# A change to a kernel

A Trainium2 kernel in raw Bass. Each change is traced through the code before it is run; then its result is given, and at the end why.

## The inputs

From the reference program:

~~~python
D_MODEL = 1024
BATCH = 1
SEQ = 256
DEPTH = 2
MEM_LEN = 256
XA_HEADS = 4
XA_HEAD_DIM = D_MODEL // XA_HEADS
D_FF = 256 * ((8 * D_MODEL // 3 + 255) // 256)
BRANCH_W = D_MODEL // 2
S5_GROUP = 16
S5_GROUPS = BRANCH_W // S5_GROUP
S5_STATE = 64
LRU_HEADS = 8
LRU_HEAD_DIM = BRANCH_W // LRU_HEADS
LRU_CONV = 4
LRU_C = 8.0
RW_HEAD_DIM = 64
RW_HEADS = BRANCH_W // RW_HEAD_DIM
RW_DECAY_RANK = 64
RW_A_RANK = 64
RW_GATE_RANK = 128
RW_COLS = 3 * BRANCH_W + RW_DECAY_RANK + RW_A_RANK + RW_GATE_RANK
N_BRANCH = 3
IN_COLS = BRANCH_W + 2 * BRANCH_W + RW_COLS + N_BRANCH * D_MODEL
IN_SPLITS = [BRANCH_W, 2 * BRANCH_W, 3 * BRANCH_W, 3 * BRANCH_W + RW_COLS]
RW_SPLITS = [BRANCH_W, 2 * BRANCH_W, 3 * BRANCH_W, 3 * BRANCH_W + RW_DECAY_RANK,
             3 * BRANCH_W + RW_DECAY_RANK + RW_A_RANK]
ALPHA = (2 * DEPTH) ** 0.25
BETA = (8 * DEPTH) ** -0.25
LN_EPS = 1e-5
RW_GN_EPS = 64e-5
kernel_name = "hybrid_s5_rglru_rwkv7_deepnorm_trunk"
~~~

The reference program's inputs, by name, type and shape:

~~~text
x: float32 [1, 256, 1024]
mem: float32 [1, 256, 1024]
ffn1_wg: float32 [2, 1024, 2816]
ffn1_wu: float32 [2, 1024, 2816]
ffn1_wd: float32 [2, 2816, 1024]
ln1_g: float32 [2, 1024]
ln1_b: float32 [2, 1024]
w_in: float32 [2, 1024, 6400]
s5_lam_re: float32 [2, 32, 64]
s5_lam_im: float32 [2, 32, 64]
s5_log_dt: float32 [2, 32]
s5_b_re: float32 [2, 32, 64, 16]
s5_b_im: float32 [2, 32, 64, 16]
s5_c_re: float32 [2, 32, 16, 64]
s5_c_im: float32 [2, 32, 16, 64]
s5_d: float32 [2, 512]
s5_glu_w1: float32 [2, 512, 1024]
s5_glu_w2: float32 [2, 512, 1024]
lru_conv_w: float32 [2, 4, 512]
lru_conv_b: float32 [2, 512]
lru_wa: float32 [2, 8, 64, 64]
lru_ba: float32 [2, 512]
lru_wx: float32 [2, 8, 64, 64]
lru_bx: float32 [2, 512]
lru_lambda: float32 [2, 512]
lru_w_out: float32 [2, 512, 1024]
rw_mu: float32 [2, 1792]
rw_w0: float32 [2, 512]
rw_w_up: float32 [2, 64, 512]
rw_a0: float32 [2, 512]
rw_a_up: float32 [2, 64, 512]
rw_g_up: float32 [2, 128, 512]
rw_k_k: float32 [2, 512]
rw_k_a: float32 [2, 512]
rw_r_k: float32 [2, 8, 64]
rw_ln_g: float32 [2, 512]
rw_ln_b: float32 [2, 512]
rw_w_out: float32 [2, 512, 1024]
mix_w_out: float32 [2, 1024, 1024]
ln2_g: float32 [2, 1024]
ln2_b: float32 [2, 1024]
xa_wq: float32 [2, 1024, 1024]
xa_wkv: float32 [2, 1024, 2048]
xa_wo: float32 [2, 1024, 1024]
ln3_g: float32 [2, 1024]
ln3_b: float32 [2, 1024]
ffn2_wg: float32 [2, 1024, 2816]
ffn2_wu: float32 [2, 1024, 2816]
ffn2_wd: float32 [2, 2816, 1024]
ln4_g: float32 [2, 1024]
ln4_b: float32 [2, 1024]
~~~

## The kernel

This version passes the check below. Parts that the changes do not touch are left out, as marked.

~~~python
from contextlib import ExitStack
import concourse.bass as bass
import numpy as np
from concourse import mybir
ALU = mybir.AluOpType
ACT = mybir.ActivationFunctionType
AX = mybir.AxisListType
F32 = mybir.dt.float32
F32R = mybir.dt.float32r
P = 128
D = 1024
T = 256
M = 256
L = 2
F = 2816
W = 512
NF = F // P
ND = D // P
# ... lines 19 to 33 left out
SPLIT = 3
# ... lines 35 to 46 left out
ROWS_B = [(f"ln{n}_{x}", ND) for n in range(4) for x in "gb"]
# ... lines 48 to 51 left out
    at, where = start, {}
# ... lines 53 to 56 left out
CCOL, NCONST = columns(CONST)
# ... lines 58 to 82 left out
def ffn_items(i):
    out = []
    for j in range(NF // 2):
        out += [(f"g{i}", j), (f"u{i}", j)]
        if i == 0 and j == 8:
            out.append(("cT", 0))
        if i == 0 and j == 1:
            out.append(("rowsT", 0))
        if j >= 1:
            out.append((f"d{i}", j - 1))
    return out + [(f"d{i}", NF // 2 - 1)]
def plan():
    zs = [("z", j) for j in (0, 1, 6, 7, 8, 9, 10, 11, 12, 2, 3, 4, 5)]
    mid = [("gate", j) for j in range(4)] + [("w1", 0), ("w2", 0), ("w1", 1), ("w2", 1)]
    mid += [("gate", j) for j in range(4, 8)] + [("lru", 0), ("lru", 1)] + [("gate", j) for j in range(8, 12)]
    mid += [("memT", 0)] + [("k", j) for j in range(4)] + [("v", 0), ("rw", 0), ("rw", 1), ("v", 1)]
    mid += [("mix", j) for j in range(4)] + [("v", 2), ("v", 3)]
# ... lines 100 to 110 stand in the diff
POOL_LO = [("g0", 0, 0), ("g1", 0, 0), ("z", 0, 0)]
SPLIT_AT = {}
LO_AT = {}
for _n, _x in enumerate(PIECES * L):
    if _x[0] not in PLAIN:
        _who = "pool" if _x in POOL_LO else "dve"
        SPLIT_AT[_n] = len(SPLIT_AT)
        LO_AT[_n] = (_who, sum(w == _who for w, _ in LO_AT.values()))
SPLITS = list(SPLIT_AT)
ROTA = [(x, b) for x in PLAN for b in range(BANKS_OF.get(x[0], 0))]
ROTA_AT = {x: n for n, x in enumerate(ROTA)}
ZORD = [x[1] for x in PLAN if x[0] == "z"]
def trunk(nc, io, consts, out):
    with ExitStack() as ctx:
        cursor = [(nc.sbuf_base + 63) // 32 * 32]
        def sb(name, n, dtype=F32):
            t = nc.alloc_sbuf_tensor_at(name, [P, n], dtype, offset=cursor[0])
            cursor[0] += 4 * n
            return t, cursor[0] - 4 * n
        def rounded(name, place, at, *dims):
            n = 1
            for d in dims:
                n *= d
            return view(nc.alloc_sbuf_tensor_at(name, [P, n], F32R, offset=place + 4 * at), 0, *dims)
        per_layer, layer = {}, [0]
        def sem(name, n=None):
            s = nc.alloc_semaphore(name)
            per_layer[s.name] = n
            return s
        def at(s, n):
            return s, layer[0] * per_layer[s.name] + n
        raw, raw_at = sb("ring_raw", RAW * PIECE)
# ... lines 143 to 150 stand in the diff
        work, w_at = sb("work", 10240)
        cst, _ = sb("constants", (NCONST + 7) // 8 * 8)
        pcol, _ = sb("param_columns", 2 * P)
        small, _ = sb("small", 512)
        wgate, _ = sb("lru_gate_weights", 2 * NW * P)
        ups, _ = sb("up_weights", 2 * W)
        bT, _ = sb("s5_b", 2 * NW * P)
        cT, _ = sb("s5_c", 2 * NW * P)
        def view(region, at, *dims):
            n = 1
            for d in dims:
                n *= d
            v = region[:, at:at + n]
            if len(dims) == 1:
                return v
            names = "abcd"[:len(dims)]
            return v.rearrange(f"p ({' '.join(names)}) -> p {' '.join(names)}",
                               **{x: d for x, d in zip(names[1:], dims[1:])})
# ... lines 169 to 171 left out
        def ccol(k):
            a = CCOL["cols"][0]
            return cst[:, a + k:a + k + 1]
        HALF_PI, TINY, GNE, NEG_HALF, LNE, ONE, ZERO = (ccol(k) for k in range(7))
        ident = const("ident")
        def pc(name, k=0, n=1):
# ... lines 178 to 184 stand in the diff
        BK = view(reg_a, 4096, NW, NC, 2, C)
        attn_p = view(reg_a, 0, XH, NT, M)
        attn_pT = view(reg_a, 2048, XH, 2, T)
        oT = [rounded("oT_hi", a_at, 4096, ND, T), rounded("oT_lo", w_at, 8192, ND, T)]
        cosT = view(reg_r, 0, NS, H)
        sinT = view(reg_r, 2048, NS, H)
# ... lines 191 to 197 left out
        memT = [rounded("memT_hi", r_at, 0, ND, M), rounded("memT_lo", r_at, 2048, ND, M)]
        kmT = view(reg_r, 4096, ND, M)
# ... lines 200 to 233 left out
        sil = [view(work, 4096 + 512 * i, 512) for i in range(2)]
        htmp = [view(work, 5120 + 512 * i, 512) for i in range(2)]
        bt_tmp = [view(work, 8192 + 256 * i, NS, 16) for i in range(2)]
        c_tmp = [view(work, 8704 + 512 * i, NS, 32) for i in range(2)]
        xf = view(work, 6144, ND, T)
        qT = view(work, 4096, ND, T)
        merged_r = [rounded("merged_hi", w_at, 5120, ND, T), rounded("merged_lo", w_at, 7168, ND, T)]
# ... lines 241 to 264 left out
        u_, w_, w2_, pl = (small_cols(n, NW) for n in ("u", "w", "w2", "pl"))
# ... lines 266 to 270 left out
        banks = [ctx.enter_context(nc.psum_tensor(f"bank{b}", [P, 512], F32)) for b in range(4)]
        upper = ctx.enter_context(nc.psum_tensor("banks4to7", [P, 2048], F32))
# ... lines 273 to 279 left out
        def rota(kind, j, b=0):
            return ROTA_AT[((kind, j), b)] % 4
# ... lines 282 to 292 left out
        s_piece = sem("piece_multiplied", len(PIECES))
        s_hi = sem("weights_hi")
        s_lo = {"dve": sem("weights_lo_dve"), "pool": sem("weights_lo_pool")}
        s_hh = sem("hidden_hi", NF)
        s_hl = sem("hidden_lo", NF)
        s_xTp = sem("xT_lo_from_pool", 8)
        s_mh = sem("merged_hi", 4)
        s_ml = sem("merged_lo", 4)
        s_memTl = sem("memory_lo", 4)
        s_oh = sem("o_hi", 4)
        s_par = sem("parameters_loaded", 16 * N_PAR_DMA)
        s_raw = sem("s5_matrices_loaded", 16 * 13)
        s_lnw = sem("ln_weights_loaded", 128)
# ... lines 306 to 311 stand in the diff
        s_lnv = sem("ln_variance", 8)
        s_lnr = sem("ln_rstd", 8)
        s_lnb = sem("ln_bias", 4)
        s_lnc = sem("ln_second_tile_centred", 4)
        s_xha = sem("xT_hi_from_act", 8)
        s_xhd = sem("xT_hi_from_dve", 8)
# ... lines 318 to 408 left out
        s_sc = sem("scores", 4)
        s_mx = sem("score_max", 4)
        s_ex2 = sem("softmax_exp", 4)
        s_pn = sem("softmax_normalised", 4)
        s_pT = sem("p_turned", 4)
        s_pTe = sem("p_turned_evac", 4)
# ... lines 415 to 426 stand in the diff
                return s_bce, b + 1
            if kind == "bT":
                return s_bce, 2 + b + 1
            if kind == "k0":
                return s_bce, 7
            if kind == "s5o":
                return s_y5d, j + 1
            if kind == "memT":
# ... lines 435 to 439 left out
            if kind == "w2":
                return s_glu, 2 * j + b + 1
            if kind == "w1":
# ... lines 443 to 456 left out
        def source(l, kind, j, m):
            def rows(w, k0, nk, c0, n):
                part = w[l, bass.ds(k0 * P, nk * P), bass.ds(c0, n)]
                return part.rearrange("(k p) n -> p k n", p=P), nk, n
            if kind in PLAIN:
                w = {"w1": "s5_glu_w1", "w2": "s5_glu_w2", "lru": "lru_w_out", "rw": "rw_w_out"}[kind]
# ... lines 463 to 466 left out
            if kind == "v":
                return rows(io["xa_wkv"], ND // 2 * m, ND // 2, D + 256 * j, 256)
            w, c0 = {"g0": ("ffn1_wg", 0), "u0": ("ffn1_wu", 0), "g1": ("ffn2_wg", 0), "u1": ("ffn2_wu", 0),
                     "z": ("w_in", 0), "gate": ("w_in", GATE0), "k": ("xa_wkv", 0),
                     "q": ("xa_wq", 0)}[kind]
            return rows(io[w], 0, ND, j * 256 + (c0 + P * m), P)
        def slot(ring, i, nk, cols):
            return ring[:, i * PIECE:i * PIECE + nk * cols].rearrange("p (k n) -> p k n", k=nk)
        def number(kind, j, m, l=None):
            return (layer[0] if l is None else l) * len(PIECES) + INDEX[(kind, j, m)]
# ... lines 477 to 482 left out
        def hi_flat(f):
            return ring_hi[:, (f % SPLIT) * PIECE:(f % SPLIT + 1) * PIECE]
        def split_index(kind, j, m=1, ahead=0, l=None, further=True):
            i = min(SPLIT_AT[number(kind, j, m, l)] + ahead, len(SPLITS) - 1)
# ... lines 487 to 491 left out
        def done_chunk(eng, kind, j):
            eng.wait_ge(*at(s_piece, INDEX[(kind, j, 1)] + 1))
# ... lines 494 to 496 left out
            def mark(self, ins, s):
                ins.then_inc(s, 1)
                self.n[s.name] = self.n.get(s.name, 0) + 1
                return self.n[s.name]
            def then(self, ins, s=None):
                s = s or self.chain
                self.eng.wait_ge(s, self.mark(ins, s))
        block = ctx.enter_context(nc.Block())
        @block.sync
        def _(sp):
# ... lines 507 to 509 left out
            def parameters(l):
# ... lines 511 to 515 left out
                for name, (r0, n) in PCOL_A.items():
                    if name == "log_dt":
                        a = io["s5_log_dt"][l].rearrange("(s g) -> s g", g=2)
                        out.append((dt_raw[r0:r0 + n, :], a, s_par))
# ... lines 520 to 523 left out
                    elif name == "conv_w":
# ... lines 525 to 527 left out
                    out.append((prow[r0:r0 + n, 0, :], a, s_par))
                for name, (r0, n) in PCOL_B.items():
                    a = io[f"ln{int(name[2]) + 1}_{name[-1]}"][l]
                    out.append((prow[r0 - P:r0 - P + n, 1, :], a.rearrange("(n c) -> n c", c=P), s_par))
                assert len(out) == N_PAR_DMA
                for par in range(2):
                    for g, name in enumerate(("lru_wa", "lru_wx")):
                        out.append((view(wgate, 512 * g, NW, P)[C * par:C * par + C, :, C * par:C * par + C],
                                    io[name][l].rearrange("(t h) i j -> h i t j", h=2)[par], s_raw))
                for g, name in enumerate(("s5_b_re", "s5_b_im")):
                    for h in range(2):
                        out.append((b_raw[g][64 * h:64 * h + 64],
                                    io[name][l].rearrange("(s h) q c -> h q s c", h=2)[h], s_raw))
                for g, name in enumerate(("s5_c_re", "s5_c_im")):
                    out.append((c_raw[g], io[name][l].rearrange("(t g) c q -> (g c) t q", t=NW), s_raw))
                out.append((ups[0:C, 0:W], io["rw_w_up"][l], s_raw))
                out.append((ups[C:P, 0:W], io["rw_a_up"][l], s_raw))
                out.append((ups[:, W:2 * W], io["rw_g_up"][l], s_raw))
                return out
            def piece(l, n):
                kind, j, m = PIECES[n]
                n += l * len(PIECES)
                if n >= RAW:
                    sp.wait_ge(s_piece, n - RAW + 1)
                src, nk, cols = source(l, kind, j, m)
                sp.dma_start(slot(raw, n % RAW, nk, cols), src).then_inc(s_w[n % RAW], 16)
            for l in range(L):
                params = parameters(l)
                if l == 0:
# ... lines 557 to 561 left out
                    for n in range(RAW, len(PIECES)):
                        piece(0, n)
                        for dst, src, s in params[:13 if n < RAW + 2 else 4]:
                            sp.dma_start(dst, src).then_inc(s, 16)
                        del params[:13 if n < RAW + 2 else 4]
                else:
                    for n in range(len(PIECES)):
                        piece(l, n)
                        for dst, src, s in params[4 * n:4 * n + 4]:
                            sp.dma_start(dst, src).then_inc(s, 16)
# ... lines 572 to 576 left out
        def _(pe):
            mm = nc.tensor.matmul
            def claim(kind, j, b=0):
                r = ROTA_AT[((kind, j), b)]
                if r >= 4:
                    pe.wait_ge(*at(*released(*ROTA[r - 4])))
                elif layer[0]:
                    s, v = released(*max((x for x in ROTA if ROTA_AT[x] % 4 == r), key=ROTA_AT.get))
                    pe.wait_ge(*at(s, v - per_layer[s.name]))
                return banks[r % 4]
            def take(kind, j, m):
                n = number(kind, j, m)
                who, i = LO_AT[n]
                pe.wait_ge(s_lo[who], i + 1)
                _, nk, cols = source(0, kind, j, m)
                return [slot(ring_hi, SPLIT_AT[n] % SPLIT, nk, cols), slot(ring_lo, n % RAW, nk, cols)]
            def mm3(o, a, b, first, last, **kw):
                mm(o, a[0], b[0], start=first, stop=False, **kw)
                mm(o, a[0], b[1], start=False, stop=False, **kw)
                return mm(o, a[1], b[0], start=False, stop=last, **kw)
            def half_chunk(kind, j, m, src, ready=None):
                if kind in PLAIN:
                    n = number(kind, j, m)
                    loaded(pe, n)
                    w, o = slot(raw, n % RAW, NW, 256), claim(kind, j, m)
                    for c in range(2):
# ... lines 603 to 608 stand in the diff
                    o = banks[rota(kind, j)]
                    w = take(kind, j, m)
                    for i, k in enumerate(range(ND) if kind == "k" else (4, 5, 0, 1, 6, 7, 2, 3)):
                        if ready is not None and i % 2 == 0:
                            ready(k // 2)
                        last = mm3(o[:, m * T:(m + 1) * T], [x[:, k, :] for x in w], [x[:, k, :] for x in src],
# ... lines 615 to 623 stand in the diff
                            if n is None:
                                pe.wait_ge(s_preA if k < 4 else s_preD, k // 2 % 2 + 1)
                            elif k < 4:
                                pe.wait_ge(*at(s_xha, 2 * n + k // 2 + 1))
# ... lines 628 to 635 stand in the diff
                            if n is None:
                                pe.wait_ge(s_preX, i // 2 + 1)
                            elif k < 4:
# ... lines 639 to 645 stand in the diff
                half_chunk(kind, j, 0, src, ready)
                half_chunk(kind, j, 1, src)
            def token_piece(kind, j, m, src, first):
                w = take(kind, j, m)
                for t in range(NT):
                    for h in range(2):
                        last = mm3(banks[4 + 2 * t + h][:, :], [x[:, held(kind, j) + m, t * P:(t + 1) * P] for x in src],
                                   [x[:, 0, 512 * h:512 * (h + 1)] for x in w], first and m == 0, False)
                last.then_inc(s_piece, 1)
            def by_token(kind, j, src, first, last_chunk):
                if last_chunk:
                    return token_last(kind, j, src)
                for m in range(2):
                    token_piece(kind, j, m, src, first)
            def token_last(kind, j, src):
                ws = [take(kind, j, m) for m in range(2)]
                for t in range(NT):
                    for h in range(2):
                        for m, w in enumerate(ws):
                            last = mm3(banks[4 + 2 * t + h][:, :], [x[:, held(kind, j) + m, t * P:(t + 1) * P] for x in src],
                                       [x[:, 0, 512 * h:512 * (h + 1)] for x in w], False, m == 1)
                            if t == 1 and h == 1:
                                last.then_inc(s_piece, 1)
                            elif m == 1:
                                last.then_inc(s_acc, 1)
            def ffn(i):
                for kind, j in ffn_items(i):
                    if kind[0] in "gu":
                        if kind == "g0" and j == 0 and layer[0] == 0:
                            first_chunk(kind, j, None)
                            pe.wait_ge(s_cst, 16)
                        elif kind[0] == "g" and j == 0:
                            first_chunk(kind, j, 2 if i else -1)
                        else:
                            by_channel(kind, j, xT)
                    elif kind == "cT":
                        turn_bc("cT", (0, 1))
                    elif kind == "rowsT":
                        o = claim("rowsT", 0)
# ... lines 685 to 689 left out
                    else:
                        if j == 0 and (i or layer[0]):
                            pe.wait_ge(*at(s_lny, 3 * NT * i))
                        pe.wait_ge(*at(s_hl, i * (NF // 2) + j + 1))
                        by_token(kind, j, hT, j == 0, j == NF // 2 - 1)
            def ln_turn(n, between=None):
# ... lines 696 to 700 left out
                for d in range(ND):
# ... lines 702 to 711 left out
            def turn_bc(kind, bs):
                for b in bs:
                    o, src = claim(kind, 0, b), (c_bd if kind == "cT" else b_bd)[b]
                    pe.wait_ge(*at(s_p3, b + 1 + (2 if kind == "bT" else 0)))
                    for t in range(NW):
                        last = nc.tensor.transpose(o[:, t * P:(t + 1) * P], src[:, t, :], ident)
                    last.then_inc(s_bcT, 1)
            def s5_k0():
                o = claim("k0", 0)
                for t in range(NW):
                    for i in range(2):
                        for q in range(4):
                            c = slice(32 * q, 32 * q + 32)
                            last = mm(o[c, 32 * t:32 * t + 32], b_bd[i][:, t, c], view(cT, 512 * i, NW, P)[:, t, c],
                                      start=(t == 0 and i == 0), stop=(i == 1), skip_group_check=True)
# ... lines 727 to 736 left out
            for i in range(15):
                mm(banks[1][:, 0:P], ident, ident, start=True, stop=True)
            for l in range(L):
                layer[0] = l
                ffn(0)
                turn_bc("bT", (0, 1))
                ln_turn(0, lambda: turn_bc("bT", (2, 3)))
                zq = list(ZORD)
                def z_chunk():
                    if len(zq) == len(ZORD):
                        first_chunk("z", zq.pop(0), 0)
                    else:
                        by_channel("z", zq.pop(0), xT)
                def s5_in(t):
# ... lines 751 to 756 left out
                    for i in range(2):
                        for j, w in enumerate((bT1, bT)):
                            for q in range(4):
                                r = slice(32 * q, 32 * q + 32)
                                last = mm(banks[4 + q][:, H * i:H * i + H], view(w, 512 * i, NW, P)[r, t, :],
# ... lines 762 to 764 left out
                def s5_out(t):
# ... lines 766 to 769 left out
                    o = claim("s5o", t)[:, 0:T].rearrange("p (j k) -> p j k", j=2)
                    def term(j, at_k, n, w, c, i, stop=False):
                        for q in range(4):
                            r = slice(32 * q, 32 * q + 32)
                            last = mm(o[r, j, at_k:at_k + n], w[:, t, r], s5n[t % 2][q % 2][:, c, q // 2, i, 0:n],
                                      start=False, stop=stop, skip_group_check=True)
                        return last
                    for q in range(4):
                        r = slice(32 * q, 32 * q + 32)
                        mm(o[r, 0, :], k0T[r, t, :], zu2[r, t, :, 0], start=True, stop=False, skip_group_check=True)
                    for j in range(2):
                        at_k, n = (1, H - 1) if j == 0 else (0, H)
                        cr, ci = (view((cT1, cT)[j], 512 * i, NW, P) for i in range(2))
# ... lines 783 to 945 left out
                for i in range(5):
# ... lines 947 to 955 left out
                    kind, j, src = fill[i]
# ... lines 957 to 975 left out
                for c in range(NC):
# ... lines 977 to 1009 left out
                    for h in range(8):
# ... lines 1011 to 1014 left out
                        last = mm(o, SV[:, c, h, :], G[:, 2 * q + par, C:P], start=(t == 0), stop=(c == 0),
                                  skip_group_check=True)
                    if c >= 1:
                        for h in range(8):
                            t, par = h // 2, h % 2
                            r = slice(C * par, C * par + C)
                            last = mm(banks[5 - par][r, 256 + t * C:256 + (t + 1) * C], S0[c % 2][r, t, :],
                                      AR[r, t, c, 1, :], start=False, stop=True, skip_group_check=True)
                    last.then_inc(s_y, 1)
                pe.wait_ge(*at(s_memld, 16))
                os = [claim("memT", 0, b) for b in range(4)]
                for b in range(4):
                    for d in (2 * b, 2 * b + 1):
                        for t in range(2):
                            last = nc.tensor.transpose(os[b][:, (d % 2) * M + t * P:(d % 2) * M + (t + 1) * P],
# ... lines 1030 to 1032 left out
                for h in range(2):
                    last = mm(banks[4 + h][:, :], const("heads"), yT[:, 2 * h:2 * h + 2, :], start=True, stop=True)
                last.then_inc(s_mean, 1)
                def memory_values(j):
                    o = claim("v", j)
                    for m in range(2):
                        w = take("v", j, m)
                        for t in range(2):
                            for k in range(ND // 2):
                                last = mm3(o[:, t * 256:(t + 1) * 256],
                                           [x[:, ND // 2 * m + k, t * P:(t + 1) * P] for x in memT],
                                           [x[:, k, :] for x in w], m == 0 and t == 0 and k == 0,
                                           m == 1 and k == ND // 2 - 1, skip_group_check=True)
                        last.then_inc(s_piece, 1)
                by_channel("k", 0, memT, lambda b: pe.wait_ge(*at(s_memTl, b + 1)))
                pe.wait_ge(*at(s_ysq, 1))
                for h in range(2):
                    last = mm(banks[6 + h][:, :], const("heads"), wk[1][:, 2 * h:2 * h + 2, :], start=True, stop=True)
                last.then_inc(s_var, 1)
                for j in range(1, 4):
                    by_channel("k", j, memT)
# ... lines 1054 to 1065 left out
                def scores(h):
# ... lines 1067 to 1069 left out
                    o = claim("attn", h)
                    for t in range(NT):
                        for d in range(2):
                            last = mm(o[:, t * M:(t + 1) * M], qT[:, 2 * h + d, t * P:(t + 1) * P],
                                      kmT[:, 2 * h + d, :], start=(d == 0), stop=(d == 1))
                    last.then_inc(s_sc, 1)
                def turn_p(h):
                    pe.wait_ge(*at(s_pn, h + 1))
                    for t in range(NT):
                        for m in range(2):
                            last = nc.tensor.transpose(banks[rota("attn", h)][:, m * T + t * P:m * T + (t + 1) * P],
                                                       attn_p[:, h, t, m * P:(m + 1) * P], ident)
                    last.then_inc(s_pT, 1)
                def values(h):
                    pe.wait_ge(*at(s_pTe, h + 1))
                    for d in range(2):
                        for m in range(2):
                            last = mm(banks[rota("attn", h)][:, d * T:(d + 1) * T], vm[:, m, (2 * h + d) * P:(2 * h + d + 1) * P],
# ... lines 1088 to 1090 left out
                by_channel("q", 1, xT)
                scores(0)
                by_channel("q", 2, xT)
                scores(1)
                by_channel("q", 3, xT)
# ... lines 1096 to 1121 left out
        def _(act):
            st = Steps(act, c_act)
            def f(o, i, func, **kw):
                return nc.scalar.activation(o, i, func, **kw)
            hi_at = [0]
            def hi_to(kind, j, m=1, ahead=0, l=None, further=True):
                while hi_at[0] <= split_index(kind, j, m, ahead, l, further):
                    i = hi_at[0]
                    if i >= SPLIT:
                        act.wait_ge(s_piece, SPLITS[i - SPLIT] + 1)
                    loaded(act, SPLITS[i])
                    st.mark(f(hi_flat(i), raw_flat(SPLITS[i]), ACT.Copy), s_hi)
                    hi_at[0] += 1
# ... lines 1135 to 1143 left out
            def ln(n):
                def affine(o, b):
                    for d in (2 * b, 2 * b + 1):
                        ins = f(o[:, d, :], bank(4 + b, 2, T)[:, d % 2, :], ACT.Identity, scale=pc(f"ln{n}_g", d),
                                bias=pc(f"ln{n}_b", d))
                    return ins
                for b in range(2):
                    act.wait_ge(*at(s_lnT, 5 * n + 4 + b))
                    st.mark(affine(xT[0], b), s_xha)
# ... lines 1153 to 1163 stand in the diff
                if j >= HELD:
                    done_chunk(act, f"d{i}", j - HELD)
                at_j = held("d", j)
                st.mark(f(hT[0][:, at_j:at_j + 2, :].rearrange("p a t -> p (a t)"), htmp[j % 2], ACT.Copy), s_hh)
            def rotation(q, *piece):
                act.wait_ge(*at(s_rot, 4 * q + 1))
# ... lines 1170 to 1174 left out
            for b in range(2):
                act.wait_ge(s_preT, 3 + b)
                f(xT[0][:, 2 * b:2 * b + 2, :], bank(4 + b, 2, T), ACT.Copy).then_inc(s_preA, 1)
            for l in range(L):
                layer[0] = l
# ... lines 1180 to 1192 left out
                def prep_evac(kind, bs):
                    for b in bs:
                        o = banks[rota(kind, 0, b)][:, :]
                        act.wait_ge(*at(s_bcT, b + 1 + (2 if kind == "bT" else 0)))
                        if kind == "bT":
                            ins = f(view(bT if b < 2 else bT1, 512 * (b % 2), 512), o, ACT.Copy)
                        else:
                            ins = f(view(cT, 512 * b, 512), o, ACT.Copy, scale=-1.0 if b else 1.0)
# ... lines 1201 to 1203 left out
                steps = {2: [prep1], 4: [prep2, prep3], 5: [lambda: rotation(0, "u0", 5, 0)],
                         7: [lambda: rotation(1, "u0", 7, 0)], 9: [lambda: prep_evac("cT", (0, 1))]}
                for j in range(NF // 2):
                    if j in steps:
                        hi_to("g0", j)
# ... lines 1209 to 1212 left out
                def ln_weights(n):
                    if n or layer[0]:
# ... lines 1215 to 1218 left out
                    for k, x in enumerate("gb"):
                        act.dma_start(lnbc[:, k, :], io[f"ln{n + 1}_{x}"][l].unsqueeze(0).to_broadcast([P, D]))\
# ... lines 1221 to 1224 left out
                prep_evac("bT", (0, 1))
# ... lines 1226 to 1228 left out
                prep_evac("bT", (2, 3))
# ... lines 1230 to 1234 left out
                for j in ZORD:
                    hi_to("z", j, ahead=1)
                    done_chunk(act, "z", j)
                    func = ACT.Gelu_apprx_tanh if j in (4, 5) else ACT.Copy
                    st.mark(f(dst[j], bank(rota("z", j), 2, T), func), s_z)
# ... lines 1240 to 1243 left out
                    if j == ZORD[0]:
                        act.wait_ge(*at(s_k0, 1))
                        st.mark(f(k0T.rearrange("p t c -> p (t c)"), banks[rota("k0", 0)][:, 0:P], ACT.Copy), s_bce)
# ... lines 1247 to 1254 left out
                def gate_evac(j):
                    done_chunk(act, "gate", j)
                    if j >= 4:
                        act.wait_ge(*at(s_m, j - 3))
                    st.mark(f(gates[:, 2 * (j % 4):2 * (j % 4) + 2, :], bank(rota("gate", j), 2, T), ACT.Sigmoid),
# ... lines 1260 to 1280 left out
                def glu_sigmoid(j):
                    for b in range(2):
                        act.wait_ge(*at(s_piece, INDEX[("w2", j, b)] + 1))
                        if j:
                            act.wait_ge(*at(s_m, b + 1))
                        st.mark(f(glu[:, 2 * b:2 * b + 2, :], bank(rota("w2", j, b), 2, T), ACT.Sigmoid), s_glu)
# ... lines 1287 to 1392 left out
                def softmax_exp(h):
                    act.wait_ge(*at(s_mx, h + 1))
                    for t in range(NT):
                        k = NT * h + t
                        ins = f(attn_p[:, h, t, :], banks[rota("attn", h)][:, t * M:(t + 1) * M], ACT.Exp, bias=nmax[:, k:k + 1],
                                scale=1.0 / 16.0, accum_out=rsum[:, k:k + 1])
                    st.mark(ins, s_ex2)
                def q_evac(j):
                    done_chunk(act, "q", j)
                    st.mark(f(qT[:, 2 * j:2 * j + 2, :], bank(rota("q", j), 2, T), ACT.Copy), s_q)
                def p_evac(h):
                    act.wait_ge(*at(s_pT, h + 1))
                    st.mark(f(attn_pT[:, h, :, :], bank(rota("attn", h), 2, T), ACT.Copy), s_pTe)
                def o_hi(h):
                    act.wait_ge(*at(s_o, h + 1))
                    st.mark(f(oT[0][:, 2 * h:2 * h + 2, :], bank(rota("attn", h), 2, T), ACT.Copy), s_oh)
# ... lines 1409 to 1435 left out
                hi_to("g1", 0, 0, further=False)
                normalise(2, 0)
                hi_to("g1", 0, 1, further=False)
                normalise(2, 1)
                ln(2)
                for j in range(NF // 2):
# ... lines 1442 to 1444 left out
                hi_to("d1", NF // 2 - 1, further=False)
                if l + 1 < L:
                    hi_to("g0", 0, 0, l=l + 1, further=False)
                    normalise(3, 0)
                    hi_to("g0", 0, 1, l=l + 1, further=False)
# ... lines 1450 to 1454 left out
        def _(dve):
# ... lines 1456 to 1459 left out
            def lo_to(kind, j, m=1, ahead=0, l=None, further=True):
                while lo_at[0] <= split_index(kind, j, m, ahead, l, further):
                    i = lo_at[0]
                    if LO_AT[SPLITS[i]][0] == "dve":
                        dve.wait_ge(s_hi, i + 1)
                        n = SPLITS[i]
                        st.mark(tt(lo_flat(n), raw_flat(n), hi_flat(i), ALU.subtract), s_lo["dve"])
                    lo_at[0] += 1
            def ln(n, kind, j, scale, after, within=(), between=(), halfway=()):
                if n or layer[0]:
                    dve.wait_ge(*at(s_xg, max(4 * n - 2, 0)))
                for t in range(NT):
                    for h in range(2):
                        if t == 0 or h == 0:
                            dve.wait_ge(*at(s_acc, 3 * n + 2 * t + h + 1))
                        else:
                            done_chunk(dve, kind, j)
# ... lines 1477 to 1488 left out
                if not (n == 3 and layer[0] == L - 1):
# ... lines 1490 to 1494 left out
                if n == 3 and layer[0] == L - 1:
# ... lines 1496 to 1506 left out
                for b in range(2, 4):
                    dve.wait_ge(*at(s_lnT, 5 * n + b))
                    st.mark(affine(xT[0], b), s_xhd)
                for piece in after:
                    lo_to(*piece, further=False)
                for b in range(2, 4):
                    sl = slice(2 * b, 2 * b + 2)
# ... lines 1514 to 1525 stand in the diff
            for b in (2, 3, 0, 1):
                if b >= 2:
                    dve.wait_ge(s_preD, b - 1)
                else:
                    dve.wait_ge(s_preA, b + 1)
                sl = slice(2 * b, 2 * b + 2)
                tt(xT[1][:, sl, :], bank(4 + b, 2, T), xT[0][:, sl, :], ALU.subtract).then_inc(s_preX, 1)
            def prep():
                dve.wait_ge(*at(s_rowsT, 1))
                o = banks[rota("rowsT", 0)]
# ... lines 1536 to 1539 left out
            def prep_a():
# ... lines 1541 to 1550 left out
                lo_to("g0", 3)
# ... lines 1552 to 1560 left out
                lo_to("u0", 3, 0)
# ... lines 1562 to 1566 left out
            def prep_b():
# ... lines 1568 to 1575 left out
                lo_to("u0", 5)
# ... lines 1577 to 1599 left out
            def rotation_angle(q):
# ... lines 1601 to 1604 left out
                lo_to("g0", j)
                st.then(ts(rot[1], rot[0], MAGIC, None, ALU.add))
                st.then(ts(rot[1], rot[1], MAGIC, None, ALU.subtract))
                lo_to("u0", j, 0)
                st.then(tt(rot[0], rot[0], rot[1], ALU.subtract), s_rot)
                lo_to("u0", j, 1, further=False)
# ... lines 1611 to 1619 left out
            for l in range(L):
                layer[0] = l
                for j in range(NF // 2):
                    lo_to("g0", j, 0)
# ... lines 1624 to 1629 left out
                    if j in (5, 7):
                        rotation_combine((j - 5) // 2, ("g0", j), ("u0", j, 0))
# ... lines 1632 to 1634 left out
                    if j == 5:
                        lo_to("g0", 6, 0)
                        prep_c()
                lo_to("d0", NF // 2 - 1, further=False)
                ln(0, "d0", NF // 2 - 1, 0.5 / ALPHA, [("z", ZORD[0])])
                def s5_half(t, b, piece):
                    sl = slice(4 * t + b, 4 * t + b + 3, 2)
                    cs, sn = (x[:, sl, :].unsqueeze(2).to_broadcast([P, 2, 2, H]) for x in (cosT, sinT))
                    src = upper[:, :].rearrange("p (h b c) -> p h b c", h=2, b=2)[:, :, b, 0:T]\
                        .rearrange("p h (i k) -> p h i k", i=2)
                    dve.wait_ge(*at(s_bu, 2 * t + b + 1))
                    tt(s5m[:, 0], src, cs, ALU.mult)
                    st.then(tt(s5m[:, 1], src, sn, ALU.mult), s_fwd)
# ... lines 1648 to 1864 left out
                for c in range(NC):
# ... lines 1866 to 1870 left out
                    if c < NC - 1:
                        dve.wait_ge(*at(s_Sn, c + 1))
                        pcb = pC[:, :, c:c + 1].to_broadcast([P, NW, C])
                        src, new = bank(7, 2, NW, C)[:, 0], S0[(c + 1) % 2]
# ... lines 1875 to 1975 left out
        def _(pool):
# ... lines 1977 to 2005 left out
            def piece_lo(kind, j, m, l=None):
                n = number(kind, j, m, l)
                i = SPLIT_AT[n]
                pool.wait_ge(s_hi, i + 1)
                st.then(tt(lo_flat(n), raw_flat(n), hi_flat(i), ALU.subtract), s_lo["pool"])
            def hidden_lo(i, j):
                pool.wait_ge(*at(s_hh, i * (NF // 2) + j + 1))
                at_j = held("d", j)
                hi, lo = (x[:, at_j:at_j + 2, :].rearrange("p a t -> p (a t)") for x in hT)
# ... lines 2015 to 2093 left out
~~~

## The check

Each version is built for the chip and then run in the instruction-level simulator with its race detector on. The run must end, and the outputs must be finite and agree with the reference within bounds. A version can fail by a data race, a semaphore race, a deadlock, NaN or inf, wrong values, a read of memory that it has not written, or a refusal by the build. The simulator fills memory that was never written with NaN and refuses most reads of bytes that still belong to an earlier tile.

## Change 1, to the kernel above

~~~diff
--- before.py
+++ after.py
@@ -100,11 +100,11 @@
     zs = [zs[0], ("k0", 0)] + zs[1:6] + [("s5o", 0)] + zs[6:8] + [("s5o", 1)] + zs[8:10] + [("s5o", 2)] + zs[10:] + [("s5o", 3)]
     out = ffn_items(0) + [("bT", 0)] + zs + mid + [("q", j) for j in range(4)] + [("attn", h) for h in range(XH)]
     return out + [("wo", j) for j in range(4)] + ffn_items(1)
-BANKS_OF = {"rowsT": 1, "memT": 4, "cT": 2, "bT": 4, "k0": 1, "s5o": 1, "g0": 1, "u0": 1, "g1": 1, "u1": 1, "z": 1, "gate": 1, "w1": 2, "w2": 2,
+BANKS_OF = {"rowsT": 1, "memT": 4, "cT": 2, "bT": 4, "k0": 1, "s5o": 1, "g0": 2, "u0": 2, "g1": 2, "u1": 2, "z": 1, "gate": 1, "w1": 2, "w2": 2,
             "lru": 2, "rw": 2, "k": 1, "v": 1, "q": 1, "attn": 1}
 NOT_WEIGHTS = ("attn", "rowsT", "cT", "bT", "k0", "s5o", "memT")
 PLAN = plan()
-FFN_KINDS = "gud"
+WIDE = ("g0", "u0", "g1", "u1")
 PIECES = [(kind, j, m) for kind, j in PLAN if kind not in NOT_WEIGHTS for m in range(2)]
 INDEX = {x: n for n, x in enumerate(PIECES)}
 PLAIN = ("w1", "w2", "lru", "rw")
@@ -143,8 +143,7 @@
         ring_lo = nc.alloc_sbuf_tensor_at("ring_lo", [P, RAW * PIECE], F32R, offset=raw_at)
         ring_hi, _ = sb("ring_hi", SPLIT * PIECE, F32R)
         xtok_t, _ = sb("x_tok", NT * D)
-        xTh_t, _ = sb("xT_hi", ND * T, F32R)
-        xTl_t, _ = sb("xT_lo", ND * T, F32R)
+        xT_t, _ = sb("xT", 2 * ND * T, F32R)
         reg_a, a_at = sb("region_a", 6144)
         reg_r, r_at = sb("region_r", 8192)
         reg_z, _ = sb("region_z", 4 * T + RWT * (T + 1) + 4 * (T + 3) + 4 * T + 6)
@@ -178,7 +177,8 @@
             a = (PCOL_A if name in PCOL_A else PCOL_B)[name][0]
             return pcol[:, a + k:a + k + n]
         xtok = view(xtok_t, 0, NT, D)
-        xT = [view(xTh_t, 0, ND, T), view(xTl_t, 0, ND, T)]
+        xT = [view(xT_t, i * ND * T, ND, T) for i in range(2)]
+        xT_both = view(xT_t, 0, 2, ND, T)
         hT = [rounded("hT_hi", a_at, 0, 2 * HELD, T), rounded("hT_lo", w_at, 6144, 2 * HELD, T)]
         gates = view(reg_a, 0, ND, T)
         merged = view(reg_a, 2048, ND, T)
@@ -306,6 +306,7 @@
         s_memld = sem("memory_loaded", 16)
         s_rowsT = sem("parameter_rows_turned", 1)
         s_pcol = sem("parameter_columns", 1)
+        s_sum = sem("ffn_halves_added", 4 * NF)
         s_silu = sem("silu_done", NF)
         s_h = sem("hidden_done", NF)
         s_lny = sem("ln_residual_read", 8)
@@ -415,12 +416,12 @@
         s_o = sem("o_product", 4)
         s_oe = sem("o_evac", 4)
         c_act, c_dve, c_pool = sem("act_chain"), sem("dve_chain"), sem("pool_chain")
+        def sum_count(kind, j, m):
+            return 4 * (int(kind[1]) * (NF // 2) + j) + (2 if kind[0] == "u" else 0) + m + 1
         def released(item, b):
             kind, j = item
-            if kind in ("g0", "u0"):
-                return s_h, j + 1
-            if kind in ("g1", "u1"):
-                return s_h, NF // 2 + j + 1
+            if kind in WIDE:
+                return s_sum, sum_count(kind, j, b)
             if kind == "rowsT":
                 return s_pcol, 1
             if kind == "cT":
@@ -603,6 +604,17 @@
                         for k in range(NW):
                             last = mm(o[:, c * T:(c + 1) * T], w[:, k, c * P:(c + 1) * P], src[:, k, :],
                                       start=(k == 0), stop=(k == NW - 1))
+                elif kind in WIDE:
+                    n, o = number(kind, j, m), claim(kind, j, m)
+                    pe.wait_ge(s_hi, SPLIT_AT[n] + 1)
+                    hi = slot(ring_hi, SPLIT_AT[n] % SPLIT, ND, P)
+                    both = o[:, :].rearrange("p (a t) -> p a t", a=2)
+                    for k in range(ND):
+                        mm(both, hi[:, k, :], xT_both[:, :, k, :], start=(k == 0), stop=(k == ND - 1), skip_group_check=True)
+                    lo = take(kind, j, m)[1]
+                    for k in range(ND):
+                        last = mm(o[:, 0:T], lo[:, k, :], src[0][:, k, :], start=False, stop=(k == ND - 1),
+                                  skip_group_check=True)
                 else:
                     if m == 0:
                         claim(kind, j)
@@ -615,9 +627,12 @@
                                    i == 0, i == ND - 1)
                 last.then_inc(s_piece, 1)
             def first_chunk(kind, j, n):
-                o, order = claim(kind, j), (4, 5, 6, 7, 0, 1, 2, 3)
-                ws = []
+                order, wide = (4, 5, 6, 7, 0, 1, 2, 3), kind in WIDE
+                ws, os = [], []
                 for m in range(2):
+                    if wide or m == 0:
+                        o = claim(kind, j, m)
+                    os.append((o[:, 0:T], o[:, T:2 * T]) if wide else (o[:, m * T:(m + 1) * T],) * 2)
                     ws.append(take(kind, j, m))
                     for i, k in enumerate(order):
                         if m == 0 and i % 2 == 0:
@@ -628,8 +643,8 @@
                             else:
                                 pe.wait_ge(*at(s_xhd, 2 * n + k // 2 - 1))
                         for w in ws[m]:
-                            mm(o[:, m * T:(m + 1) * T], w[:, k, :], xT[0][:, k, :], start=(m == 0 and i == 0 and w is ws[0][0]),
-                               stop=False, skip_group_check=True)
+                            mm(os[m][0], w[:, k, :], xT[0][:, k, :], start=((wide or m == 0) and i == 0 and w is ws[m][0]),
+                               stop=(wide and i == ND - 1 and w is ws[m][1]), skip_group_check=True)
                 for m in range(2):
                     for i, k in enumerate(order):
                         if m == 0 and i % 2 == 0:
@@ -639,7 +654,7 @@
                                 pe.wait_ge(*at(s_xTp, 2 * n + k // 2 + 1))
                             else:
                                 pe.wait_ge(*at(s_xTd, 2 * n + k // 2 - 1))
-                        last = mm(o[:, m * T:(m + 1) * T], ws[m][0][:, k, :], xT[1][:, k, :], start=False,
+                        last = mm(os[m][1], ws[m][0][:, k, :], xT[1][:, k, :], start=False,
                                   stop=(i == ND - 1), skip_group_check=True)
                     last.then_inc(s_piece, 1)
             def by_channel(kind, j, src, ready=None):
@@ -1153,11 +1168,9 @@
                 for b in range(2):
                     st.mark(affine(xf, b), s_xTa)
             def silu(i, j):
-                hi_to(f"u{i}", j, 0)
-                done_chunk(act, f"g{i}", j)
-                if layer[0] or i * (NF // 2) + j >= 2:
-                    act.wait_ge(*at(s_h, i * (NF // 2) + j - 1))
-                st.mark(f(sil[j % 2], banks[rota(f"g{i}", j)][:, :], ACT.Silu), s_silu)
+                hi_to(f"u{i}", j, 1, ahead=1, further=False)
+                act.wait_ge(*at(s_sum, sum_count(f"g{i}", j, 1)))
+                st.mark(f(sil[j % 2], sil[j % 2], ACT.Silu), s_silu)
             def hidden_hi(i, j):
                 hi_to(f"u{i}", j, 1, ahead=2)
                 act.wait_ge(*at(s_h, i * (NF // 2) + j + 1))
@@ -1514,12 +1527,27 @@
                     st.then(affine(xf, b))
                     st.mark(tt(xT[1][:, sl, :], xf[:, sl, :], xT[0][:, sl, :], ALU.subtract), s_xTd)
             def hidden(i, j):
-                lo_to(f"u{i}", j, 1, 1)
-                dve.wait_ge(*at(s_silu, i * (NF // 2) + j + 1))
+                def add_halves(kind, m, o):
+                    dve.wait_ge(*at(s_piece, INDEX[(kind, j, m)] + 1))
+                    x = banks[rota(kind, j, m)]
+                    ins = v.tensor_reduce(o[:, m * T:(m + 1) * T], x.rearrange("p (a t) -> p t a", a=2), AX.X, ALU.add)
+                    if kind[0] == "g" or m == 0:
+                        return st.mark(ins, s_sum)
+                    st.then(ins, s_sum)
+                g, u = f"g{i}", f"u{i}"
+                lo_to(u, j, 1, further=False)
+                if layer[0] or i * (NF // 2) + j >= 2:
+                    dve.wait_ge(*at(s_h, i * (NF // 2) + j - 1))
+                add_halves(g, 0, sil[j % 2])
+                add_halves(g, 1, sil[j % 2])
+                lo_to(u, j, 1, 1, further=False)
                 if layer[0] or i * (NF // 2) + j >= 2:
                     dve.wait_ge(*at(s_hl, i * (NF // 2) + j - 1))
-                done_chunk(dve, f"u{i}", j)
-                st.mark(tt(htmp[j % 2], sil[j % 2], banks[rota(f"u{i}", j)][:, :], ALU.mult), s_h)
+                add_halves(u, 0, htmp[j % 2])
+                lo_to(u, j, 1, 2, further=False)
+                add_halves(u, 1, htmp[j % 2])
+                dve.wait_ge(*at(s_silu, i * (NF // 2) + j + 1))
+                st.mark(tt(htmp[j % 2], sil[j % 2], htmp[j % 2], ALU.mult), s_h)
             for b in (2, 3):
                 dve.wait_ge(s_preT, b - 1)
                 v.tensor_copy(xT[0][:, 2 * b:2 * b + 2, :], bank(4 + b, 2, T)).then_inc(s_preD, 1)
~~~

### Trace

1. The diff, in order.
- `BANKS_OF` gives g0, u0, g1, u1 two rotation banks each. `FFN_KINDS` goes and `WIDE` comes.
- `xT_hi` and `xT_lo` become one F32R tensor `xT_t`, plus the view `xT_both`.
- New semaphore `s_sum`, 4*NF per layer. `released` uses it through `sum_count`.
- `half_chunk` gains a WIDE branch: one 512-column hi product and a 256-column lo product.
- `first_chunk` splits its output over two banks when wide.
- `silu` works in place on `sil` after `s_sum`. It loses `done_chunk` and an `s_h` wait.
- `hidden` adds bank halves with `tensor_reduce` and multiplies into `htmp` in place.

2. `xT_t` holds 2*8*256 = 4096 columns, 16 KiB, exactly the two old tensors. `xT_both[:, :, k, :]` is [128, 2, 256], with a step of 2048 elements between hi and lo. Both steps stay inside the partition row. The output `both` is 512 fp32, 2 KiB, one bank, which is the matmul limit. The moving operand is 512 columns, also the limit.

3. Arithmetic of a wide piece. Columns 0:256 get hi·xhi, then lo·xhi with `start=False`; columns 256:512 get hi·xlo. Their sum is the old three-term product. The k=0 `start` clears the bank's written bits and sets all 512 columns; later matmuls add. `stop` has no effect on the bits, so continuing after it still accumulates.

4. `first_chunk`: does `os[m][1]` start cleanly? The first matmul into each bank has `start` at i=0 with `w is ws[m][0]`. It clears the whole 2 KiB bank, columns 256:512 included, although it writes only 0:256. The first xT_lo matmul there finds clear bits and overwrites; the next seven add. The m=1 bank is claimed separately and gets its own start. For z, `(wide or m == 0)` leaves a single start and both `os` entries name one region, as before.

5. Is xT complete when the wide branch reads it without `ready`? `first_chunk` precedes every `by_channel` of g or u on the same queue, and it waits on `s_preA`/`s_preD`/`s_preX`, or on `s_xha`, `s_xhd`, `s_xTp`, `s_xTd`. Weights: `pe.wait_ge(s_hi, SPLIT_AT[n] + 1)` covers the hi slot, and `take` waits for the lo part. ACT reuses a hi slot only after `s_piece` passes `SPLITS[i - SPLIT] + 1`, incremented by the piece's last matmul.

6. Counts of `s_sum`. Item (i=0,j=0): g halves 1, 2; u halves 3, 4. Middle (0,5): 21..24. Last (1,10): 4*21+4 = 88 = 4*NF. Layer 1 adds 88. All increments come from VectorE, a strict FIFO, and every fourth add is waited for by `st.then`. Hence 4k+2 cannot be met without both g adds.

7. Bank rotation. Indices: g(0) 0,1; u(0) 2,3; g(1) 4,5; u(1) 6,7; rowsT 8; g(2) 9,10; u(2) 11,12. So rowsT waits for index 4, g(1) half 0: count 5. g(2) half 1 waits for index 6, count 7. u(2) half 1 waits for rowsT itself, that is `s_pcol`. Previously rowsT was index 4 and its follower was u(3) at index 8, so the wait has moved one trip earlier.

8. Does that close a cycle? `hidden(0, 2)` needs piece u(2) half 1, so VectorE must run `prep()` first. Its call is in left-out lines. ACT runs `prep1` at j=2 before `silu(0, 2)`, and `hidden(0, 2)` needs that silu. If `prep1` reads the columns that `s_pcol` announces, the passing order already required `prep()` before `hidden(0, 2)`. The body of `prep1` is left out, so this stays a residual risk, not a finding.

9. cT follows u(8): it takes the banks of g(8), and u(9) takes cT's. ACT runs `prep_evac("cT", (0, 1))` at j=9 before `silu(0, 9)`, so u(9) is not held by something behind it. After FFN1 the four bT banks wait for g(10) and u(10) sums. In layer 1, r<4 claims use `v - per_layer[s.name]`, that is v-88 for `s_sum`, correct.

10. A middle trip j against deadlock; pieces g0 g1 u0 u1 d(j-1)0 d(j-1)1, SPLIT=3.
- ACT's `silu` makes hi up to d(j-1)0, needing only piece g1 finished.
- VectorE makes lo through u1. Hi of u1 needs g0 finished, whose lo came earlier and whose bank was summed in trip j-1.
- VectorE adds g halves, freeing ACT's `s_sum` wait. Its lo of d(j-1)0 is served by the hi made before that wait.
- It adds u half 0, then needs hi of d(j-1)1. ACT makes that in `hidden_hi`, after silu and before its `s_h` wait, needing piece u0.
- Then u half 1 and `s_silu`. No cycle.
At j=0 the two pieces after u1 are g(1)'s, and the same argument holds. At j=10 they are d(9)'s; d(10) is handled after the loop.

11. `sil` hazards. The removed ACT wait on `s_h` protected `sil[j % 2]`. VectorE is now the first writer and waits for `s_h` at j-1, covering its own multiply of j-2, which had waited for `s_silu`. ACT waits for both g adds before its in-place Silu; VectorE waits for `s_silu` before reading. At i=1, j=0 that count leaves j=10 uncovered, but `ln` in between waits for d0's last chunk, which PE issues after all hidden work.

12. `htmp` hazards. `s_hl` at j-1 says the pool finished j-2, and the pool had waited for `s_hh`, so ACT's read is covered as well. The multiply reads `htmp` after `st.then(ins, s_sum)`, a completion wait that a VectorE read-after-write needs.

13. PSUM conflicts: the reduce reads a bank only after that piece's `s_piece`, and PE rewrites it only after its sum. ACT no longer reads these banks.

14. Operands: `tensor_reduce` has one fp32 PSUM input, reduces along the free dimension over two elements 256 apart, and writes fp32 SBUF, legal on VectorE. `x.rearrange` is called on the tensor rather than a slice; the tensor form of rearrange exists. `FFN_KINDS` has no use in the printed lines; left-out lines cannot be checked.

15. Weighing: no printed line yields a fault. The riskiest new access is the in-place `sil` shared by VectorE and ACT, closed by `act.wait_ge(*at(s_sum, sum_count(f"g{i}", j, 1)))` with the VectorE waits on `s_h` and `s_silu`. The main doubt is the earlier rowsT release, which would hang if `prep()` came late. The forecast is a pass.

Verdict before the run: it passes the check (chance of passing: 77 in 100).

### Result

The version passed the check. It also gave the right result on a Trainium2 chip.

## Why change 1 passed

A near version read memory that it had not written, or went out of bounds:

~~~text
RuntimeError: Attempt to read data for sbuf tensor xT_hi_and_lo_66 (id: 23) accessed memory that's potentially conflicting with
  - xT_hi_53 (line 127, 
~~~

From that version to this one:

~~~diff
--- before.py
+++ after.py
@@ -144,6 +144,5 @@
         ring_hi, _ = sb("ring_hi", SPLIT * PIECE, F32R)
         xtok_t, _ = sb("x_tok", NT * D)
-        xTh_t, xT_at = sb("xT_hi", ND * T, F32R)
-        xTl_t, _ = sb("xT_lo", ND * T, F32R)
+        xT_t, _ = sb("xT", 2 * ND * T, F32R)
         reg_a, a_at = sb("region_a", 6144)
         reg_r, r_at = sb("region_r", 8192)
@@ -179,6 +178,6 @@
             return pcol[:, a + k:a + k + n]
         xtok = view(xtok_t, 0, NT, D)
-        xT = [view(xTh_t, 0, ND, T), view(xTl_t, 0, ND, T)]
-        xT_both = rounded("xT_hi_and_lo", xT_at, 0, 2, ND, T)
+        xT = [view(xT_t, i * ND * T, ND, T) for i in range(2)]
+        xT_both = view(xT_t, 0, 2, ND, T)
         hT = [rounded("hT_hi", a_at, 0, 2 * HELD, T), rounded("hT_lo", w_at, 6144, 2 * HELD, T)]
         gates = view(reg_a, 0, ND, T)
~~~

`xT_both` reads hi and lo through one operand, so its bytes must have been written under the name it reads. Here `xT = [view(xT_t, i * ND * T, ND, T) for i in range(2)]` and `xT_both = view(xT_t, 0, 2, ND, T)` are views of one tensor. The writes through `xT[0]` and `xT[1]` therefore belong to the tensor that `mm(both, hi[:, k, :], xT_both[:, :, k, :], ...)` reads.

The near version wrote `xT_hi` and `xT_lo` and read a third tensor, `rounded("xT_hi_and_lo", xT_at, 0, 2, ND, T)`, at the same offset. Its message names the read of `xT_hi_and_lo` as potentially conflicting with `xT_hi`. The rule is the check's own: most reads of bytes that still belong to another tile are refused, and this matmul operand's is among them. The message is cut after the first conflict; that `xT_lo` follows is likely. In these lines only tensor identity differs: bytes and layout match.

The arithmetic holds too. The k=0 matmul starts all 512 columns, the lo product adds to columns 0:256, and `add_halves` sums both halves after `s_piece`. The bank is reused only after its `s_sum` count. The near version on a chip: not run.

The trace in hindsight. Steps 3 to 6 and 11 to 13 decided it: accumulation, bank release and the in-place `sil` and `htmp` all recount correctly, 88 being 4*21+4. Step 2 recounted 4096 columns and 16 KiB but never asked under which tensor name those bytes are written and read, so it missed the near version's risk. Step 8 rested on left-out lines for `prep()` and `prep1`, and step 10 on the unprinted order of ACT's calls; step 14 assumed that `rearrange` works on the tensor itself. The pass settles that call for the build, and the early rowsT release for the simulated run and for the chip run made.

To carry over. When a change joins two buffers into one matmul operand, check that writers and reader use views of the same allocated tensor; under this simulator's rule, equal byte addresses under a second name are not enough.
